# Layer-0 expert combine of one token tile moved from the vector engine to the scalar and GpSimd engines

A Trainium2 kernel in raw Bass, reviewed for correctness before it was run.

## The reference

~~~python
import math
import jax, jax.numpy as jnp
from jax import lax
import numpy as np
D_MODEL = 1024
BATCH = 1
SEQ = 512
DEPTH = 2
N_MIXERS = 2
RMS_EPS = 1e-6
NEG_INF = -1e30
A_HEADS = 16
A_KV_HEADS = 4
A_HEAD_DIM = D_MODEL // A_HEADS
A_WINDOW = 128
A_BLOCK = 128
A_IN = (A_HEADS + 2 * A_KV_HEADS) * A_HEAD_DIM
B_HEADS = 8
B_HEAD_DIM = D_MODEL // B_HEADS
B_CONV = 4
B_CHUNK = 64
B_IN = 4 * D_MODEL + 4 * B_HEADS
N_GROUPS = 4
EXPERTS_PER_GROUP = 8
N_EXPERTS = N_GROUPS * EXPERTS_PER_GROUP
TOP_K = 2
D_EXPERT = D_MODEL // 4
kernel_name = "hybrid_swa_gdn_hmoe_encoder"
def rmsnorm(x, g):
    xf = x.astype(jnp.float32)
    y = xf * lax.rsqrt(jnp.mean(xf * xf, axis=-1, keepdims=True) + RMS_EPS) * g.astype(jnp.float32)
    return y.astype(x.dtype)
def l2norm(x):
    return x * lax.rsqrt(jnp.sum(x * x, axis=-1, keepdims=True) + RMS_EPS)
def alibi_slopes(n_heads):
    return np.array([2.0 ** (-8.0 * (h + 1) / n_heads) for h in range(n_heads)], np.float32)
def windowed_attention(h, w_in, q_gain, k_gain, sink, w_out):
    B, S, _ = h.shape
    H, G, dh, BLK = A_HEADS, A_KV_HEADS, A_HEAD_DIM, A_BLOCK
    R = H // G
    nb = S // BLK
    proj = h @ w_in
    q, k, v = jnp.split(proj, [H * dh, (H + G) * dh], axis=-1)
    q = rmsnorm(q.reshape(B, S, H, dh), q_gain)
    k = rmsnorm(k.reshape(B, S, G, dh), k_gain)
    v = v.reshape(B, S, G, dh)
    qb = q.reshape(B, nb, BLK, G, R, dh)
    pad = ((0, 0), (BLK, BLK), (0, 0), (0, 0))
    kp = jnp.pad(k, pad).reshape(B, nb + 2, BLK, G, dh)
    vp = jnp.pad(v, pad).reshape(B, nb + 2, BLK, G, dh)
    kw = jnp.concatenate([kp[:, :-2], kp[:, 1:-1], kp[:, 2:]], axis=2)
    vw = jnp.concatenate([vp[:, :-2], vp[:, 1:-1], vp[:, 2:]], axis=2)
    scores = jnp.einsum('bnqgrd,bnkgd->bngrqk', qb, kw,
                        preferred_element_type=jnp.float32) * (dh ** -0.5)
    qi = np.arange(BLK)
    kj = np.arange(3 * BLK)
    dist = np.abs(BLK + qi[:, None] - kj[None, :]).astype(np.float32)
    s_abs = (np.arange(nb)[:, None] - 1) * BLK + kj[None, :]
    mask = (dist <= A_WINDOW)[None] & ((s_abs >= 0) & (s_abs < S))[:, None, :]
    slopes = alibi_slopes(H).reshape(G, R)
    alibi = -slopes[:, :, None, None] * dist[None, None]
    scores = jnp.where(mask[None, :, None, None], scores + alibi[None, None], NEG_INF)
    sink_b = sink.astype(jnp.float32).reshape(1, 1, G, R, 1, 1)
    m = jnp.maximum(jnp.max(scores, axis=-1, keepdims=True), sink_b)
    p = jnp.exp(scores - m)
    attn = p / (jnp.sum(p, axis=-1, keepdims=True) + jnp.exp(sink_b - m))
    out = jnp.einsum('bngrqk,bnkgd->bnqgrd', attn.astype(vw.dtype), vw)
    return out.reshape(B, S, H * dh) @ w_out
def short_conv(u, w):
    K, C = w.shape
    return lax.conv_general_dilated(u, w[:, None, :].astype(u.dtype), window_strides=(1,),
                                    padding=[(K // 2, K - 1 - K // 2)],
                                    dimension_numbers=('NWC', 'WIO', 'NWC'),
                                    feature_group_count=C)
def gated_delta_chunked(q, k, v, g, beta):
    B, H, S, dk = q.shape
    dv = v.shape[-1]
    C = B_CHUNK
    nc = S // C
    q = q * (dk ** -0.5)
    q, k, v = (t.reshape(B, H, nc, C, t.shape[-1]) for t in (q, k, v))
    g = g.reshape(B, H, nc, C)
    beta = beta.reshape(B, H, nc, C)
    gc = jnp.cumsum(g, axis=-1)
    tril = jnp.tril(jnp.ones((C, C), bool))
    strict = jnp.tril(jnp.ones((C, C), bool), -1)
    diff = gc[..., :, None] - gc[..., None, :]
    decay = jnp.where(tril, jnp.exp(jnp.where(tril, diff, 0.0)), 0.0)
    kb = k * beta[..., None]
    L = jnp.where(strict, jnp.einsum('bhnid,bhnjd->bhnij', kb, k) * decay, 0.0)
    a_mat = L + jnp.eye(C, dtype=L.dtype)
    rhs = jnp.concatenate([v * beta[..., None], kb * jnp.exp(gc)[..., None]], axis=-1)
    sol = lax.linalg.triangular_solve(a_mat, rhs, left_side=True, lower=True, unit_diagonal=True)
    u, w = sol[..., :dv], sol[..., dv:]
    intra = jnp.where(tril, jnp.einsum('bhnid,bhnjd->bhnij', q, k) * decay, 0.0)
    q_dec = q * jnp.exp(gc)[..., None]
    k_dec = k * jnp.exp(gc[..., -1:] - gc)[..., None]
    chunk_decay = jnp.exp(gc[..., -1])
    def step(state, xs):
        q_i, k_i, u_i, w_i, a_i, d_i = xs
        v_new = u_i - jnp.einsum('bhck,bhkv->bhcv', w_i, state)
        o_i = jnp.einsum('bhck,bhkv->bhcv', q_i, state) + jnp.einsum('bhcs,bhsv->bhcv', a_i, v_new)
        state = state * d_i[..., None, None] + jnp.einsum('bhck,bhcv->bhkv', k_i, v_new)
        return state, o_i
    xs = tuple(jnp.moveaxis(t, 2, 0) for t in (q_dec, k_dec, u, w, intra, chunk_decay))
    state0 = jnp.zeros((B, H, dk, dv), jnp.float32)
    _, o = lax.scan(step, state0, xs)
    return jnp.moveaxis(o, 0, 2).reshape(B, H, S, dv)
def gated_deltanet(h, w_in, conv_w, a_log, dt_bias, o_gain, w_out):
    B, S, D = h.shape
    H, dk = B_HEADS, B_HEAD_DIM
    proj = h @ w_in
    qkv, z, a, b = jnp.split(proj, [3 * D, 4 * D, 4 * D + 2 * H], axis=-1)
    qkv = jax.nn.silu(short_conv(qkv, conv_w))
    q, k, v = jnp.split(qkv, 3, axis=-1)
    def heads(t):
        return t.reshape(B, S, H, dk).transpose(0, 2, 1, 3).astype(jnp.float32)
    q, k, v = l2norm(heads(q)), l2norm(heads(k)), heads(v)
    a = a.astype(jnp.float32).reshape(B, S, 2, H).transpose(2, 0, 3, 1)
    b = b.astype(jnp.float32).reshape(B, S, 2, H).transpose(2, 0, 3, 1)
    A = jnp.exp(a_log.astype(jnp.float32))[:, None, :, None]
    g = -A * jax.nn.softplus(a + dt_bias.astype(jnp.float32)[:, None, :, None])
    beta = jax.nn.sigmoid(b)
    o_fwd = gated_delta_chunked(q, k, v, g[0], beta[0])
    def flip(t):
        return jnp.flip(t, axis=2)
    o_bwd = flip(gated_delta_chunked(flip(q), flip(k), flip(v), flip(g[1]), flip(beta[1])))
    o = (o_fwd + o_bwd).transpose(0, 2, 1, 3)
    o = rmsnorm(o, o_gain) * jax.nn.silu(z.reshape(B, S, H, dk).astype(jnp.float32))
    return o.reshape(B, S, D).astype(h.dtype) @ w_out
def hierarchical_moe(h, w_group, b_group, w_expert, b_expert, w_gate, w_up, w_down):
    B, S, D = h.shape
    t = h.reshape(B * S, D)
    g_logits = (t @ w_group).astype(jnp.float32) + b_group.astype(jnp.float32)
    g_prob, g_idx = lax.top_k(jax.nn.softmax(g_logits, axis=-1), 1)
    e_logits = ((t @ w_expert).astype(jnp.float32) + b_expert.astype(jnp.float32)
                ).reshape(-1, N_GROUPS, EXPERTS_PER_GROUP)
    e_sel = jnp.take_along_axis(e_logits, g_idx[:, :, None], axis=1)[:, 0]
    e_prob, e_idx = lax.top_k(jax.nn.softmax(e_sel, axis=-1), TOP_K)
    gate = g_prob * e_prob / jnp.sum(e_prob, axis=-1, keepdims=True)
    expert_id = g_idx * EXPERTS_PER_GROUP + e_idx
    combine = jnp.sum(jax.nn.one_hot(expert_id, N_EXPERTS, dtype=jnp.float32) * gate[..., None], axis=1)
    hid = jax.nn.silu(jnp.einsum('td,edf->tef', t, w_gate)) * jnp.einsum('td,edf->tef', t, w_up)
    hid = hid * combine[..., None].astype(hid.dtype)
    return jnp.einsum('tef,efd->td', hid, w_down).reshape(B, S, D)
def setup_inputs(seed: int = 0) -> dict:
    key = jax.random.key(seed)
    ks = jax.random.split(key, 24)
    n_a = (DEPTH + 1) // 2
    n_b = DEPTH // 2
    f32 = jnp.float32
    def nrm(k, shape, fan_in):
        return jax.random.normal(k, shape, f32) * fan_in ** -0.5
    def gain(k, shape):
        return 1.0 + 0.02 * jax.random.normal(k, shape, f32)
    dt = jnp.exp(jax.random.uniform(ks[12], (n_b, 2, B_HEADS), f32, math.log(1e-3), math.log(1e-1)))
    return {
        "x": jax.random.normal(ks[0], (BATCH, SEQ, D_MODEL), f32),
        "norm_mix": gain(ks[1], (DEPTH, D_MODEL)),
        "norm_ffn": gain(ks[2], (DEPTH, D_MODEL)),
        "attn_w_in": nrm(ks[3], (n_a, D_MODEL, A_IN), D_MODEL),
        "attn_q_gain": gain(ks[4], (n_a, A_HEAD_DIM)),
        "attn_k_gain": gain(ks[5], (n_a, A_HEAD_DIM)),
        "attn_sink": 0.5 * jax.random.normal(ks[6], (n_a, A_HEADS), f32),
        "attn_w_out": nrm(ks[7], (n_a, A_HEADS * A_HEAD_DIM, D_MODEL), A_HEADS * A_HEAD_DIM),
        "gdn_w_in": nrm(ks[8], (n_b, D_MODEL, B_IN), D_MODEL),
        "gdn_conv": nrm(ks[9], (n_b, B_CONV, 3 * D_MODEL), B_CONV),
        "gdn_a_log": jnp.log(jax.random.uniform(ks[10], (n_b, 2, B_HEADS), f32, 1.0, 16.0)),
        "gdn_dt_bias": dt + jnp.log(-jnp.expm1(-dt)),
        "gdn_o_gain": gain(ks[11], (n_b, B_HEAD_DIM)),
        "gdn_w_out": nrm(ks[13], (n_b, D_MODEL, D_MODEL), D_MODEL),
        "moe_w_group": nrm(ks[14], (DEPTH, D_MODEL, N_GROUPS), D_MODEL),
        "moe_b_group": 0.01 * jax.random.normal(ks[15], (DEPTH, N_GROUPS), f32),
        "moe_w_expert": nrm(ks[16], (DEPTH, D_MODEL, N_EXPERTS), D_MODEL),
        "moe_b_expert": 0.01 * jax.random.normal(ks[17], (DEPTH, N_EXPERTS), f32),
        "moe_w_gate": nrm(ks[18], (DEPTH, N_EXPERTS, D_MODEL, D_EXPERT), D_MODEL),
        "moe_w_up": nrm(ks[19], (DEPTH, N_EXPERTS, D_MODEL, D_EXPERT), D_MODEL),
        "moe_w_down": nrm(ks[20], (DEPTH, N_EXPERTS, D_EXPERT, D_MODEL), D_EXPERT),
    }
def reference(x, norm_mix, norm_ffn, attn_w_in, attn_q_gain, attn_k_gain, attn_sink, attn_w_out,
              gdn_w_in, gdn_conv, gdn_a_log, gdn_dt_bias, gdn_o_gain, gdn_w_out,
              moe_w_group, moe_b_group, moe_w_expert, moe_b_expert, moe_w_gate, moe_w_up, moe_w_down):
    for i in range(DEPTH):
        h = rmsnorm(x, norm_mix[i])
        j = i // N_MIXERS
        if i % N_MIXERS == 0:
            x = x + windowed_attention(h, attn_w_in[j], attn_q_gain[j], attn_k_gain[j],
                                       attn_sink[j], attn_w_out[j])
        else:
            x = x + gated_deltanet(h, gdn_w_in[j], gdn_conv[j], gdn_a_log[j], gdn_dt_bias[j],
                                   gdn_o_gain[j], gdn_w_out[j])
        h = rmsnorm(x, norm_ffn[i])
        x = x + hierarchical_moe(h, moe_w_group[i], moe_b_group[i], moe_w_expert[i], moe_b_expert[i],
                                 moe_w_gate[i], moe_w_up[i], moe_w_down[i])
    return x
_drawn_inputs = setup_inputs
def setup_inputs(seed=0):
    import zlib
    import numpy as np
    out = dict(_drawn_inputs(seed))
    spreads = {}
    factors = {'attn_k_gain': 2.669, 'gdn_o_gain': 2.962, 'moe_b_group': 2.872, 'attn_sink': 3.303}
    for name, (base, spread) in spreads.items():
        noise = np.random.default_rng([zlib.crc32(name.encode()), seed]).standard_normal(out[name].shape)
        drawn = base * np.exp(spread * noise) if base else spread * noise
        out[name] = __import__('jax').numpy.asarray(drawn.astype(out[name].dtype))
    for name, factor in factors.items():
        out[name] = (out[name] * factor).astype(out[name].dtype)
    return out
~~~

## The kernel before

This version passed the check below.

Parts that the change does not touch are left out, as marked.

~~~python
import numpy as np
import concourse.bass as bass
from concourse import mybir
from concourse.alu_op_type import AluOpType as ALU
from contextlib import ExitStack
F32 = mybir.dt.float32
F32R = mybir.dt.float32r
I32 = mybir.dt.int32
ACT = mybir.ActivationFunctionType
AX = mybir.AxisListType.X
P = 128
D = 1024
SEQ = 512
TT = SEQ // P
KC = D // P
EPS = 1e-6
PANEL = 512
A_HEADS, A_KV, A_DH = 16, 4, 64
A_IN = (A_HEADS + 2 * A_KV) * A_DH
BAND = 3 * P
SCORES = 12
FAR = 1e32
B_HEADS, B_DK = 8, 128
B_IN = 4 * D + 4 * B_HEADS
GROUPS, PER_GROUP = 4, 8
EXPERTS = GROUPS * PER_GROUP
F = D // 4
FC = F // P
SLOTS = 64
HALF = D // 2
PASSES = -(-SEQ // SLOTS)
ROWS = PASSES * SLOTS
NOBODY = 60000
RING = 3
AHEAD = 4
EARLY = 2
SLOT = (2 * KC * F) + FC * D
REPEL = -1e30
def build(nc, ap, out):
    ctx = ExitStack()
    with ctx:
        def sb(name, shape, dt=F32):
            return ctx.enter_context(nc.sbuf_tensor(name, shape, dt))
        def sem(name):
            return ctx.enter_context(nc.semaphore(name))
        def dram(name, shape):
            return nc.dram_tensor(name, shape, F32, kind="Internal").ap()
# ... lines 48 to 51 left out
        SHARED = (("ht", [P, KC, SEQ]), ("gain", [P, 2, D]), ("ring", [P, RING, SLOT]), ("arena", [P, 18432]))
        with ExitStack() as scope:
            ht, gain, ring, arena = [scope.enter_context(nc.sbuf_tensor(n, shape, F32)) for n, shape in SHARED]
# ... lines 55 to 64 left out
        bank = [ctx.enter_context(nc.psum_tensor(f"bank{i}", [P, PANEL], F32)) for i in range(8)]
# ... lines 66 to 83 left out
        GU_SLOTS, DN_SLOTS = 7, 8
# ... lines 85 to 87 left out
        PANELS_A = 5
        PAIR = 2 * KC * PANEL
        flat_ring = [v[:, :, :].rearrange("p r n -> p (r n)") for v in (ring, ring_r)]
        Q_AT = 17408 - 4096
        gain2 = arena[:, 17408:18432]
        SPLIT = (0, 1, 3, 4)
# ... lines 94 to 114 left out
        GB = PANELS_A
        PANELS = list(range(GB + 10))
        LOW_BY = {n: "pool" if GB < n < GB + 7 else "dve" for n in PANELS}
# ... lines 118 to 132 left out
        def split_gained_high(act, n, quarters=range(4)):
            for q in quarters:
                if q == 0:
                    act.wait_ge(panel_full[n % 2], 16 * (n // 2 + 1))
                for c in (2 * q, 2 * q + 1):
                    last = act.activation(panel(n, True, True)[:, c, :], panel(n)[:, c, :], ACT.Copy,
                                          scale=o_gain[:, c:c + 1])
                last.then_inc(panel_high, 1)
        def split_gained_low(dve, n, quarters=range(4)):
# ... lines 142 to 152 left out
        GU = 2 * KC * F
        ARENA_SLOT = 8960
        DN = FC * D
# ... lines 156 to 164 left out
        GU_LATE, DN_LATE = 3, 2
        GU_OF = [e % GU_SLOTS for e in range(EXPERTS - 4)] + [0, 3, 4, 5]
        DN_OF = [e % DN_SLOTS for e in range(EXPERTS - 1)] + [0]
# ... lines 168 to 176 left out
        CONSTS_IN, GDN_CONSTS_IN = 16 * 13, 16 * 25
# ... lines 178 to 182 left out
        TPN = [0, 2, 3, 5]
# ... lines 184 to 250 left out
        back = sem("back_sum")
        x_kept, x_again = sem("x_kept"), sem("x_again")
        def project_back_pe(pe, k, n, tpk):
            for half in range(2):
# ... lines 255 to 341 left out
        a = {n: sem("a_" + n) for n in (
            "proj", "proj_free", "squares", "sums", "roots", "unit", "qk_turned", "qk_copied",
            "scores", "biased", "bias", "negmax", "weights", "sink_less", "sink_w", "w_turned", "w_act", "w_dve",
            "values", "heads")}
        IN_ORDER = [2, 0, 1]
        UNITS_A, PAIRS_A = TT * A_HEADS, A_HEADS // 2
# ... lines 348 to 361 left out
        def attention_pe(pe):
# ... lines 363 to 386 left out
            for k in range(UNITS_A // 2 + 6):
                pair = (2 * k, 2 * k + 1)
                if pair[0] < UNITS_A:
                    pe.wait_ge(a["qk_copied"], 5 + pair_of(pair[0]))
                    if k:
                        pe.wait_ge(a["biased"], 2 * k - 1)
                    else:
                        pe.wait_ge(a["proj_free"], 8)
                    for u in pair:
                        head, n = head_of(u), block_of(u)
                        bs, o = blocks(n), A_DH * (head % 2)
# ... lines 398 to 485 left out
        def attention_dve(dve, o):
# ... lines 487 to 527 left out
            for G in range(UNITS_A // 4 + 3):
                for n in range(4):
                    u = 4 * G + n
                    if u < UNITS_A:
# ... lines 532 to 538 left out
                        dve.tensor_tensor_reduce(out=s_ring[:, u % SCORES, 0:w], in0=bank[u % 3][:, 0:w],
                                                 in1=bias_of(head)[:, at:at + w], scale=1.0, scalar=-3e38,
                                                 op0=ALU.add, op1=ALU.max,
                                                 accum_out=top[:, 0, u:u + 1]).then_inc(a["biased"], 1)
# ... lines 543 to 567 left out
        def normalise(dve, u, j, t):
            dve.wait_ge(a["roots"], u + 1)
            dve.wait_ge(a["proj_free"], u + 1)
            if j == 2:
# ... lines 572 to 588 left out
        def attention_pool(pool):
            def root(u):
                heads = 4 if u < 4 else 8
                pool.wait_ge(a["sums"], u + 1)
                pool.tensor_tensor(head_ss[:, u, 2, 0:heads], head_ss[:, u, 1, 0:heads], mhalf[:, 0:heads],
                                   ALU.pow).then_inc(a["roots"], 1)
            for u in range(8):
                root(u)
# ... lines 597 to 603 left out
        DIRS, LEVELS = 2, 7
        TOP, HB = LEVELS - 1, P // 2
        SIDES = (slice(0, HB), slice(HB, P))
        MASKS = 7
        MASKS_AT = 15360
# ... lines 609 to 674 left out
        y_out = ml.take(RING, HALF)
        y_in = [cut(2 * D * t, 2, D) for t in range(TT)]
        ml.at = 2 * D * TT
        logits = ml.take(TT, GROUPS + EXPERTS)
        oh_g = ml.take(TT, GROUPS)
        oh = ml.take(2, TT, EXPERTS)
        stat = ml.take(16, TT)
        g_exp = ml.take(TT, GROUPS)
        revs = ml.take(EXPERTS)
# ... lines 684 to 707 left out
        PER = dict(most=1, stored=16 * TT, routed=TT, logits=TT, pool_c=1, dve=2, exp_g=1, exp_e=1, onehots=1,
                   ranks=1, pos=1, placed=2 * TT, lists=1, idx=1, combined=TT)
        PER.update({n: EXPERTS for n in ("st", "turned", "xgt", "up", "silu", "hidden", "hid_turned", "hid_t",
                                         "y_sum", "y_copied")})
        s = {n: sem("moe_" + n) for n in PER}
        xg_full = [sem(f"xg_full{i}") for i in range(AHEAD)]
        y_stored = [sem(f"y_stored{i}") for i in range(RING)]
        y_back = x_in
        y_sent = x_in + gu_full[0:TT]
        Y_SENT = [16 + 32] * TT + [2 * 32 * GU_OF.count(i) for i in range(TT)]
        pick = dict(made=a["bias"], rows=a["sink_less"], kept=a["sink_w"])
        PICK = dict(made=A_HEADS, rows=PAIRS_A, kept=PAIRS_A)
# ... lines 720 to 813 left out
        LATE_DMA, LATE_WEIGHTS, LATE_STEPS, LATE = 16 * 4, 16 * 3, 11, EXPERTS * (PASSES - 1)
        STEP = dict(indices=2, turned=3, copied=4, gate_up=5, silu=6, hidden=7, hid_turned=8, hid_t=9, y=10,
# ... lines 816 to 938 left out
        def moe_act(act, l):
            act.wait_ge(s["dve"], 1 + l * PER["dve"])
            act.activation(g_exp, g_exp, ACT.Exp).then_inc(s["exp_g"], 1)
            act.wait_ge(s["dve"], 2 + l * PER["dve"])
            act.activation(stat[:, 6, :], stat[:, 5, :], ACT.Exp).then_inc(s["exp_e"], 1)
            act.wait_ge(s["idx"], 1 + l * PER["idx"])
            act.wait_ge(s["pool_c"], 1 + l * PER["pool_c"])
# ... lines 946 to 964 left out
        def moe_dve(dve, l, o):
# ... lines 966 to 968 left out
            def first_max(src, n, col, dst):
                o.step(dve.tensor_reduce(stat[:, col, :], src, AX, ALU.max))
                kk = key[:, :, 0:n]
                o.step(dve.tensor_tensor(kk, src, bc(stat[:, col, :], n), ALU.is_equal))
                o.step(dve.tensor_tensor(kk, kk, revs[:, 0:n].unsqueeze(1).to_broadcast([P, TT, n]), ALU.mult))
                o.step(dve.tensor_reduce(stat[:, 15, :], kk, AX, ALU.max))
                o.step(dve.tensor_tensor(dst, kk, bc(stat[:, 15, :], n), ALU.is_equal))
            dve.wait_ge(s["pool_c"], 1 + l * PER["pool_c"])
            dve.wait_ge(s["logits"], TT * (l + 1))
            first_max(lg, GROUPS, 0, oh_g)
            dve.tensor_tensor(g_exp, lg, bc(stat[:, 0, :], GROUPS), ALU.subtract).then_inc(s["dve"], 1)
            o.step(dve.tensor_scalar(oh_g, oh_g, -1.0, -REPEL, ALU.add, ALU.mult))
            e4 = "p t (g e) -> p t g e"
# ... lines 982 to 988 left out
            dve.tensor_tensor(oh_sum, oh[:, 0], oh[:, 1], ALU.add).then_inc(s["onehots"], 1)
            dve.tensor_tensor(stat[:, 5, :], stat[:, 2, :], stat[:, 1, :], ALU.subtract).then_inc(s["dve"], 1)
            for k in range(2):
                dve.tensor_tensor(entries[:, k].rearrange("p t (w e) -> p t w e", w=2),
# ... lines 993 to 995 left out
            dve.wait_ge(s["ranks"], 1 + l * PER["ranks"])
            found = bank[1][:, 0:TT * EXPERTS].rearrange("p (t n) -> p t n", t=TT)
            for k in range(2):
                last = dve.tensor_tensor(masked[:, k], found, oh[:, k], ALU.mult)
            o.step(last)
            o.step(dve.tensor_reduce(rank_f.rearrange("p k t -> p (k t)"), masked.rearrange("p k t e -> p (k t) e"),
                                     AX, ALU.add))
            for k in range(2):
                for t in range(TT):
                    dve.tensor_scalar(at_slot[:, k, t, :], slot_no, rank_f[:, k, t:t + 1], None, ALU.is_equal
                                      ).then_inc(s["placed"], 1)
            dve.wait_ge(s["placed"], (l + 1) * PER["placed"])
            for k in range(2):
                last = dve.tensor_tensor(picks[k].rearrange("p t (e n) -> p t e n", e=EARLY),
                                         at_slot[:, k, :, 0:SLOTS].unsqueeze(2).to_broadcast([P, TT, EARLY, SLOTS]),
                                         oh[:, k, :, 0:EARLY].unsqueeze(3).to_broadcast([P, TT, EARLY, SLOTS]),
                                         ALU.mult)
            o.step(last)
            dve.tensor_tensor(picks[0], picks[0], picks[1], ALU.add).then_inc(pick["made"], 1)
            o.step(dve.tensor_reduce(most_f, bank[1][:, TT * EXPERTS:(TT + 1) * EXPERTS], AX, ALU.max))
            dve.tensor_copy(most_i[:, :], most_f).then_inc(s["most"], 1)
            dve.wait_ge(s["lists"], 1 + l * PER["lists"])
            for w in range(2):
                last = dve.tensor_scalar(idx_i[:, w, :], bank[2][:, w * EXPERTS:(w + 1) * EXPERTS],
                                         first_of[:, w:w + 1], None, ALU.add)
            last.then_inc(s["idx"], 1)
            dve.wait_ge(pick["rows"], PICK["rows"] + 1 + l)
            dve.tensor_copy(xg[:, 0, HALF:D], pick_bank(1)[:, :]).then_inc(pick["kept"], 1)
            for k in range(2):
                last = dve.tensor_tensor(masked[:, k], oh[:, k], base.unsqueeze(1).to_broadcast([P, TT, EXPERTS]),
                                         ALU.mult)
            o.step(last)
            o.step(dve.tensor_reduce(pos_f.rearrange("p k t -> p (k t)"), masked.rearrange("p k t e -> p (k t) e"),
                                     AX, ALU.add))
            o.step(dve.tensor_tensor(pos_f, pos_f, rank_f, ALU.add))
            dve.tensor_copy(pos_i[:, :, :], pos_f).then_inc(s["pos"], 1)
            dve.wait_ge(s["exp_g"], 1 + l * PER["exp_g"])
            dve.wait_ge(s["exp_e"], 1 + l * PER["exp_e"])
            o.step(dve.tensor_reduce(stat[:, 7, :], g_exp, AX, ALU.add))
            o.step(dve.tensor_scalar(stat[:, 8, :], stat[:, 6, :], 1.0, None, ALU.add))
            o.step(dve.tensor_tensor(stat[:, 9, :], stat[:, 7, :], stat[:, 8, :], ALU.mult))
            o.step(dve.reciprocal(stat[:, 10, :], stat[:, 9, :]))
            o.step(dve.tensor_tensor(stat[:, 11, :], stat[:, 10, :], stat[:, 6, :], ALU.mult))
            def take_y(e):
                dve.wait_ge(s["y_sum"], e + 1 + l * PER["y_sum"])
                if e >= RING or l:
                    dve.wait_ge(y_stored[e % RING], 16 * (slot_uses(l, e % RING) + e // RING))
                dve.tensor_copy(y_out[:, e % RING, :], bank[3][:, :]).then_inc(s["y_copied"], 1)
            for e in range(EXPERTS):
                dve.wait_ge(s["silu"], e + 1 + l * PER["silu"])
                dve.tensor_tensor(hidden[:, e % RING, :], gated, bank[1][:, P:2 * P], ALU.mult
                                  ).then_inc(s["hidden"], 1)
                if e:
                    take_y(e - 1)
                dve.wait_ge(s["hid_turned"], e + 1 + l * PER["hid_turned"])
                dve.tensor_copy(hidden_t[:, e % RING, :], bank[2][:, 0:P]).then_inc(s["hid_t"], 1)
            take_y(EXPERTS - 1)
            def late(e, j, after):
                after(dma=2)
                dve.tensor_copy(idx_st[0:SLOTS, 0, :], late_f[0:SLOTS, :]).then_inc(late_step[l], 1)
                dve.tensor_scalar(idx_st[SLOTS:P, 0, :], late_f[SLOTS:P, :], 1.0, None, ALU.add
                                  ).then_inc(late_step[l], 1)
                after("silu")
                dve.tensor_tensor(hidden[:, 0, :], gated, bank[1][:, P:2 * P], ALU.mult).then_inc(late_step[l], 1)
                after("hid_turned")
                dve.tensor_copy(hidden_t[:, 0, :], bank[2][:, 0:P]).then_inc(late_step[l], 1)
                after("y")
                dve.tensor_copy(y_out[:, 0, :], bank[3][:, :]).then_inc(late_step[l], 1)
            late_passes(dve, l, None, late)
        def combine_best(dve, t, o):
            if t == 0:
                dve.wait_ge(x_again, 16 * TT)
            dve.wait_ge(y_back[t], 16 + 32)
            o.step(dve.scalar_tensor_tensor(out=x[:, t, :], in0=y_in[t][:, 0, :],
                                            scalar=stat[:, 10, t:t + 1], in1=x[:, t, :],
                                            op0=ALU.mult, op1=ALU.add))
        def combine_second(dve, t):
            dve.scalar_tensor_tensor(out=x[:, t, :], in0=y_in[t][:, 1, :],
                                     scalar=stat[:, 11, t:t + 1], in1=x[:, t, :],
                                     op0=ALU.mult, op1=ALU.add).then_inc(s["combined"], 1)
        def finish_dve(dve, o):
            dve.wait_ge(x_again, 16 * TT * 2)
            for k in range(2):
                for t in range(TT):
                    dve.wait_ge(y_sent[TT * k + t], Y_SENT[TT * k + t] + 16)
                    for c in (slice(0, D),) if (k, t) != (1, TT - 1) else (slice(0, HALF), slice(HALF, D)):
                        last = dve.scalar_tensor_tensor(out=x[:, t, c], in0=y_in[t][:, k, c],
                                                        scalar=stat[:, 10 + k, t:t + 1], in1=x[:, t, c],
                                                        op0=ALU.mult, op1=ALU.add)
                        if k:
                            last.then_inc(s["combined"], 1)
                        elif t == TT - 1:
                            o.step(last)
        def send_out(sp):
            for i in range(RING):
                sp.wait_ge(y_stored[i], 16 * slot_uses(2, i))
            for k in range(2):
                for t in range(TT):
                    r0 = k * SEQ + t * P
                    sp.dma_start(y_in[t][:, k, :], y_rows[1].rearrange("(r h) n -> r (h n)", h=2)[r0:r0 + P, :]
                                 ).then_inc(y_sent[TT * k + t], 16)
            for t in range(TT):
                halves = (slice(0, D),) if t < TT - 1 else (slice(0, HALF), slice(HALF, D))
                for i, c in enumerate(halves):
                    sp.wait_ge(s["combined"], TT + t + 1 + i)
                    sp.dma_start(out[0, t * P:(t + 1) * P, c], x[:, t, c]).then_inc(const_in, 16)
            sp.wait_ge(const_in, GDN_CONSTS_IN + 16 * (TT + 1))
        def read_back(sp, l):
            for i in range(RING):
                sp.wait_ge(y_stored[i], 16 * slot_uses(l + 1, i))
            for t in range(TT):
                for k in range(2):
                    r0 = k * SEQ + t * P
                    sp.dma_start(y_in[t][:, k, :], y_rows[l].rearrange("(r h) n -> r (h n)", h=2)[r0:r0 + P, :]
                                 ).then_inc(y_back[t], 16)
        def rows(w):
            return w.rearrange("(p c) n -> p c n", c=KC)
        HH, HALVES = 4, B_HEADS // 4
        CONV = 4
        CHANNELS = 3 * D // P
        gl = Layout()
        q_tr = gl.take(HH, SEQ)
        k_tr = gl.take(HH, SEQ)
        k_tok = gl.take(HH, TT, P)
        v_tok2 = gl.take(HH, TT, P)
        z_gate = cut(0, TT, D)
        ab_parts = arena_r[:, 12800:12800 + 2 * KC * 4 * B_HEADS].rearrange("p (w c n) -> p w c n", w=2, c=KC)
        state = gl.take(DIRS, HH * P)
        at0 = gl.at
        lm, lt_side = [[gl.take(HH, HB) for _ in range(2)] for _ in range(2)]
        w_buf, r_even = [[gl.take(HH, P) for _ in range(2)] for _ in range(2)]
        r_odd, s_low = [[gl.take(HH, HB) for _ in range(2)] for _ in range(2)]
        s_buf, st_buf = [[gl.take(HH, P) for _ in range(2)] for _ in range(2)]
        def sides_of(v, part=0):
            return flat_view(v)[:, part * HH * HB:(part + 1) * HH * HB].rearrange("p (h n) -> p h n", h=HH)
        w_low, top_sum = [[sides_of(v, part) for v in w_buf] for part in range(2)]
        st_of = [[sides_of(v, part) for v in st_buf] for part in range(2)]
        r_one = [r_odd, [sides_of(v, 1) for v in r_even]]
        def r_of(p, l):
            return r_one[p % 2] if l % 2 else [sides_of(v) for v in r_even]
        rhs_in, solved, q_part, e_own = w_buf, r_even, st_buf, st_buf
        ab_t = flat_view(st_buf[0])[0:4 * B_HEADS, :]
        def kept(hf, at):
            at = (GB + hf) % 2 * PAIR + at * HH * P
            return flat_ring[0][:, at:at + HH * P].rearrange("p (h n) -> p h n", h=HH)
        def a_kept(hf, c, d):
            return kept(hf, 2 * c + d)
        def m_kept(hf, c):
            return kept(hf, 2 * TT + c)
        def inverse_of(hf, d):
            return kept(hf, 3 * TT + d)
        def k_decayed(hf, d):
            return kept(hf, 3 * TT + DIRS + d)
        conv_l = Layout()
        conv_l.at = at0
        conv_acc = conv_l.take(2, SEQ)
        silu_out = conv_l.take(2, SEQ)
        sq = conv_l.take(SEQ)
        q_tok = conv_l.take(2, TT, P)
        assert conv_l.at <= gl.at
        o_square = cut(4 * D, 2, D)
# ... lines 1157 to 1169 left out
        NB = DIRS * B_HEADS
        g = {n: sem("gdn_" + n) for n in (
# ... lines 1172 to 1176 left out
            "zp", "zs", "ready")}
        g.update(taps=a["qk_copied"], osq=a["squares"], oss=a["unit"], ors=a["roots"])
        TAPS, OSQ, OSS, ORS = 12, 12, 12, 12
        def chunk(t, d):
            return t if d == 0 else TT - 1 - t
        PAIRED = ((0, TT - 1), (1, TT - 2))
# ... lines 1183 to 1224 left out
        UNITS = list(units())
        QUARTERS = [(), (0, 1), (2, 3), ()]
# ... lines 1227 to 1316 left out
        def to_tokens_pe(pe, unit):
            U = unit[0]
# ... lines 1319 to 1454 left out
        def gdn_act(act):
            for hf in range(HALVES):
                for unit in UNITS[12 * hf:12 * hf + 12]:
                    U = unit[0]
# ... lines 1459 to 1464 left out
                    if U >= 2:
                        act.wait_ge(g["silu"], U - 1)
                    act.activation(conv_acc[:, U % 2, :], bank[U % 4][:, :], ACT.Copy, scale=tap(2, unit)
                                   ).then_inc(g["u"], 1)
                    if U % 12 >= 1:
# ... lines 1470 to 1534 left out
        def channels_act(act, unit):
# ... lines 1536 to 1538 left out
            act.wait_ge(g["tc"], V + 1)
            act.activation((k_tr if w else q_tr)[:, h, :], bank[6 + U % 2][:, :], ACT.Copy,
                           scale=1.0 if w else B_DK ** -0.5).then_inc(g["kt"], 1)
        def exps_act(act, n, banks):
            hf, c = n // 4, chunk_of(n)
# ... lines 1544 to 1558 left out
        def inverse_act(act, p):
            first = p % 2 == 0
            for l in range(1, LEVELS):
                if l < TOP:
                    for slot in range(2):
                        act.wait_ge(g["r"], at_level(p, l, slot))
                        if l >= 2:
                            act.wait_ge(g["rb"], below_top(p, l - 1, slot))
                        act.activation(flat(r_of(p, l + 1)[slot]), flat(r_of(p, l)[slot]), ACT.Copy,
                                       scale=stay[:, l:l + 1]).then_inc(g["ra"], 1)
                for slot in range(2):
                    if l >= 2:
                        act.wait_ge(g["t"], at_level(p, l - 1, slot))
                        act.copy(flat(st_of[p % 2][slot]), bank[3 * slot + 2][:, 0:HH * HB]).then_inc(g["se"], 1)
                if l < TOP:
                    for slot in range(2):
                        act.activation(flat(s_low[slot]), flat(r_of(p, l)[slot]), ACT.Copy,
                                       scale=move[:, l:l + 1]).then_inc(g["rb"], 1)
                    if first and l == 1:
                        exps_act(act, 2 * p + 3, (6, 7))
# ... lines 1579 to 1592 left out
        def scan_act(act, hf, n):
            if n:
                for d in range(DIRS):
# ... lines 1596 to 1599 left out
                    for h in range(HH):
                        head = hf * HH + h
                        dst = hn[:, c, head * P:(head + 1) * P] if n == 1 else q_part[d][:, h, :]
                        last = act.activation(dst, bank[4 * d + 1][:, h * P:(h + 1) * P], ACT.Copy,
                                              scale=one("eg", c, hf, d, h))
                    last.then_inc(g["qc"], 1)
            for d in range(DIRS):
# ... lines 1607 to 1729 left out
        def gdn_dve(dve, o):
# ... lines 1731 to 1733 left out
            for hf in range(HALVES):
                for unit in UNITS[12 * hf:12 * hf + 12]:
                    U = unit[0]
# ... lines 1737 to 1941 left out
        def moe_sync(sp, l):
# ... lines 1943 to 1971 left out
            for t in range(TT):
                sp.dma_start(x[:, t, :], x_rows[l][t * P:(t + 1) * P, :]).then_inc(x_again, 16)
            def late(e, j, after):
                after()
# ... lines 1976 to 1978 left out
                    sp.dma_start(gu_home[GU_LATE][:, at:at + KC * F], src).then_inc(late_weights[l], 16)
                src = ap["moe_w_down"][l].rearrange("e (p c) n -> e p c n", c=FC)[bass.ds(e, 1)].squeeze(0)
                sp.dma_start(down(DN_LATE), src).then_inc(late_weights[l], 16)
            late_passes(sp, l, None, late)
        def load_constants(sp):
            sp.dma_start(gain[:, 1, :], ap["norm_ffn"][0:1, :].to_broadcast([P, D])).then_inc(gain_in[1], 16)
            sp.dma_start(sink, ap["attn_sink"].to_broadcast([P, A_HEADS])).then_inc(const_in, 16)
            for w, name in enumerate(("attn_q_gain", "attn_k_gain")):
                for two in range(2):
                    sp.dma_start(qk_gain[two * A_DH:(two + 1) * A_DH, w:w + 1],
                                  ap[name].rearrange("a d -> d a")).then_inc(const_in, 16)
            for l in range(2):
                sp.dma_start(router[:, l, :, 0:GROUPS], rows(ap["moe_w_group"][l])).then_inc(const_in, 16)
                sp.dma_start(router[:, l, :, GROUPS:], rows(ap["moe_w_expert"][l])).then_inc(const_in, 16)
                sp.dma_start(router_b[:, l, 0:GROUPS], ap["moe_b_group"][l:l + 1, :].to_broadcast([P, GROUPS])
                              ).then_inc(const_in, 16)
                sp.dma_start(router_b[:, l, GROUPS:], ap["moe_b_expert"][l:l + 1, :].to_broadcast([P, EXPERTS])
                              ).then_inc(const_in, 16)
        @block.sync
        def _(sp):
            for t in range(TT):
                sp.dma_start(x[:, t, :], ap["x"][0, t * P:(t + 1) * P, :]).then_inc(x_in[t], 16)
            for i, j in enumerate(IN_ORDER):
                load_panel(sp, i, rows(ap["attn_w_in"][0])[:, :, j * PANEL:(j + 1) * PANEL],
                           (a["proj"], 4) if i == 2 else None)
                if i == 1:
                    load_constants(sp)
            for j in range(2):
                load_panel(sp, 3 + j, rows(ap["attn_w_out"][0])[:, :, j * PANEL:(j + 1) * PANEL],
                           (a["proj"], 4 * j + 8))
                if j == 0:
                    sp.wait_ge(const_in, CONSTS_IN)
                    loads_gdn(sp)
            moe_first(sp, 0)
            moe_sync(sp, 0)
            w_in, w_out = rows(ap["gdn_w_in"][0]), rows(ap["gdn_w_out"][0])
            used = [(s["up"], 27), (s["y_sum"], 32)] + [(g["proj"], 4), (g["proj"], 8), (g["av"], 8), (g["proj"], 16)]
            for i in range(6):
                at = (i % 3) * D + (i // 3) * PANEL
                load_panel(sp, GB + i, w_in[:, :, at:at + PANEL], used[i])
                if i == 0:
                    read_back(sp, 0)
            for i in range(2):
                at = 3 * D + i * PANEL
                load_panel(sp, GB + 6 + i, w_in[:, :, at:at + PANEL], ((g["proj"], 20), (g["av"], 16))[i])
            moe_first(sp, 1)
            for i in range(2):
                load_panel(sp, GB + 8 + i, w_out[:, :, i * PANEL:(i + 1) * PANEL],
                           (g["zp"], 4 * i + 4))
            sp.dma_start(gain[:, 0, :], ap["norm_ffn"][1:2, :].to_broadcast([P, D])).then_inc(gain_in[1], 16)
            moe_sync(sp, 1)
            send_out(sp)
        @block.gpsimd
        def _(pool):
            o = Order(pool, chain["pool"])
            pool.memset(ident[:, :], 0.0)
            pool.memset(mhalf[:, :], -0.5)
            pool.memset(upper[:, :], 1.0)
            pool.memset(ones[:, :], 1.0)
            pool.iota(dist, [[-1, BAND]], base=P, channel_multiplier=1, allow_small_or_imprecise_dtypes=True)
            last = pool.memset(nobody[:, :], float(NOBODY))
            o.step(last)
            pool.affine_select(out=ident[:, :], in_=ident[:, :], compare_op=ALU.not_equal, fill=1.0, base=0,
                               pattern=[[-1, P]], channel_multiplier=1).then_inc(consts, 1)
            pool.affine_select(out=upper[:, :], in_=upper[:, :], compare_op=ALU.is_gt, fill=0.0, base=0,
                               pattern=[[1, P]], channel_multiplier=-1).then_inc(consts, 1)
            for t in range(TT):
                norm_root(pool, 0, t)
            pool.wait_ge(chain["dve"], 1)
            o.step(pool.affine_select(out=dist, in_=dist, compare_op=ALU.is_ge, fill=FAR, base=0,
                                      pattern=[[1, BAND]], channel_multiplier=-1))
            o.step(pool.affine_select(out=dist, in_=dist, compare_op=ALU.is_ge, fill=FAR, base=2 * P,
                                      pattern=[[-1, BAND]], channel_multiplier=1))
            attention_pool(pool)
            pool.wait_ge(a["heads"], PAIRS_A)
            masks_pool(pool, o)
            moe_constants(pool, 0, o)
            moe_pool(pool, 0, o)
            for t in range(TT):
                norm_root(pool, 2, t)
            gdn_pool(pool, o)
            moe_constants(pool, 1, o)
            moe_pool(pool, 1, o)
        @block.scalar
        def _(act):
            act.dma_start(gain[:, 0, :], ap["norm_mix"][0:1, :].to_broadcast([P, D])).then_inc(gain_in[0], 16)
            for t in range(TT):
                act.wait_ge(x_in[t], 16)
                square_rows(act, t)
            turn_act(act, 0, 0)
            split_high(act, 0, (0,))
            turn_act(act, 0, 1)
            split_high(act, 0, (1, 2, 3))
            turn_act(act, 0, 2)
            turn_act(act, 0, 3)
            act.wait_ge(const_in, CONSTS_IN)
            attention_act(act)
            act.wait_ge(a["heads"], PAIRS_A)
            for t in range(TT):
                turn_act(act, 1, t)
            project_back_act(act, 0, 1)
            moe_act(act, 0)
            act.wait_ge(s["y_sum"], EXPERTS)
            act.wait_ge(const_in, GDN_CONSTS_IN)
            act.copy(ab_parts[:, 0, :, :], ab_w[:, :, :]).then_inc(g["split"], 1)
            split_high(act, GB)
            for pair in range(2):
                for t in (2 * pair, 2 * pair + 1):
                    act.wait_ge(s["combined"], t + 1)
                    square_rows(act, t)
                for t in (2 * pair, 2 * pair + 1):
                    turn_act(act, 3, t)
            gdn_act(act)
            project_back_act(act, 1, 4)
            moe_act(act, 1)
        @block.tensor
        def _(pe):
            pe.wait_ge(consts, 2)
            for t in range(2):
                pe.wait_ge(ln["rows"], t + 1)
                turn_pe(pe, 0, t)
            attention_pe(pe)
            pe.wait_ge(a["heads"], PAIRS_A)
            for t in range(TT):
                turn_pe(pe, 1, t)
            project_back_pe(pe, 0, 3, 1)
            moe_pe(pe, 0)
            for t in range(2):
                pe.wait_ge(ln["rows"], 2 * TT + t + 1)
                turn_pe(pe, 3, t)
            for t in range(2):
                turned(pe, 3, t)
            for U in range(2):
                first_unit_half(pe, U)
            pe.wait_ge(ln["rows"], 2 * TT + 3)
            turn_pe(pe, 3, 2)
            first_unit_half(pe, 2)
            pe.wait_ge(ln["rows"], 2 * TT + 4)
            turn_pe(pe, 3, 3)
            first_unit_half(pe, 3)
            gdn_pe(pe)
            project_back_pe(pe, 1, GB + 8, 4)
            moe_pe(pe, 1)
        @block.vector
        def _(dve):
            o = Order(dve, chain["dve"])
            dve.wait_ge(chain["pool"], 1)
            norm_dve(dve, 0, 0)
            norm_dve(dve, 0, 1)
            turn_dve(dve, 0, 0)
            split_low(dve, 0, (0,))
            norm_dve(dve, 0, 2)
            split_low(dve, 0, (1,))
            turn_dve(dve, 0, 1)
            split_low(dve, 0, (2, 3))
            norm_dve(dve, 0, 3)
            turn_dve(dve, 0, 2)
            turn_dve(dve, 0, 3)
            dve.wait_ge(const_in, CONSTS_IN)
            attention_dve(dve, o)
            for t in range(TT):
                turn_dve(dve, 1, t)
            masks_dve(dve, o)
            project_back_dve(dve, 0, 1)
            moe_dve(dve, 0, o)
            dve.wait_ge(g["split"], 1)
            dve.tensor_tensor(ab_parts[:, 1, :, :], ab_w[:, :, :], ab_parts[:, 0, :, :].bitcast(F32), ALU.subtract
                              ).then_inc(g["split"], 1)
            split_low(dve, GB)
            for t in range(2):
                combine_best(dve, t, o)
                combine_second(dve, t)
            norm_dve(dve, 2, 0)
            combine_best(dve, 2, o)
            norm_dve(dve, 2, 1)
            turn_dve(dve, 3, 0)
            combine_second(dve, 2)
            turn_dve(dve, 3, 1)
            combine_best(dve, 3, o)
            combine_second(dve, 3)
            norm_dve(dve, 2, 2)
            norm_dve(dve, 2, 3)
            turn_dve(dve, 3, 2)
            turn_dve(dve, 3, 3)
            gdn_dve(dve, o)
            project_back_dve(dve, 1, 4)
            moe_dve(dve, 1, o)
            finish_dve(dve, o)
_OUT = ((1, SEQ, D), "float32")
def kernel(**inputs):
    import concourse.bacc as bacc
    from concourse.bass_utils import run_bass_kernel_spmd
    nc = bacc.Bacc("TRN2", target_bir_lowering=False, num_devices=1, dynamic_dma_scratch_size=8192)
    arrays, aps = {}, {}
    for name, value in inputs.items():
        value = np.ascontiguousarray(value)
        arrays["in_" + name] = value
        aps[name] = nc.dram_tensor("in_" + name, value.shape, mybir.dt.from_np(value.dtype),
                                   kind="ExternalInput").ap()
    out = nc.dram_tensor("out_0", _OUT[0], F32, kind="ExternalOutput").ap()
    build(nc, aps, out)
    done = run_bass_kernel_spmd(nc, [arrays], core_ids=[0])
    return done.results[0]["out_0"]
~~~

## The change

After the first MoE layer the vector engine combined all four token tiles, which held up the norm and transposes that open the GDN layer. The change takes tile 2 off that engine. The scalar engine multiplies its two gathered expert rows in place by the gates `stat[:, 10, t]` and `stat[:, 11, t]`, and GpSimd adds both terms into `x`. The handshake between the two reuses the attention semaphore `a["roots"]` above its final count of 12. The scalar engine squares tiles 2 and 3 once all four `combined` increments are in.

~~~diff
--- before.py
+++ after.py
@@ -1072,8 +1072,21 @@
         def combine_second(dve, t):
             dve.scalar_tensor_tensor(out=x[:, t, :], in0=y_in[t][:, 1, :],
                                      scalar=stat[:, 11, t:t + 1], in1=x[:, t, :],
                                      op0=ALU.mult, op1=ALU.add).then_inc(s["combined"], 1)
+        scaled, SCALED = a["roots"], 12
+        TERMS_TILE = 2
+        def scale_terms(act, t):
+            act.wait_ge(y_back[t], 16 + 32)
+            for k in range(2):
+                act.activation(y_in[t][:, k, :], y_in[t][:, k, :], ACT.Copy, scale=stat[:, 10 + k, t:t + 1]
+                               ).then_inc(scaled, 1)
+        def combine_scaled(pool, t, o):
+            pool.wait_ge(x_again, 16 * TT)
+            pool.wait_ge(scaled, SCALED + 1)
+            o.step(pool.tensor_tensor(x[:, t, :], x[:, t, :], y_in[t][:, 0, :], ALU.add))
+            pool.wait_ge(scaled, SCALED + 2)
+            pool.tensor_tensor(x[:, t, :], x[:, t, :], y_in[t][:, 1, :], ALU.add).then_inc(s["combined"], 1)
         def finish_dve(dve, o):
             dve.wait_ge(x_again, 16 * TT * 2)
             for k in range(2):
                 for t in range(TT):
@@ -2055,8 +2068,10 @@
             moe_constants(pool, 0, o)
             moe_pool(pool, 0, o)
             for t in range(TT):
                 norm_root(pool, 2, t)
+                if t == 1:
+                    combine_scaled(pool, TERMS_TILE, o)
             gdn_pool(pool, o)
             moe_constants(pool, 1, o)
             moe_pool(pool, 1, o)
         @block.scalar
@@ -2083,10 +2098,12 @@
             act.copy(ab_parts[:, 0, :, :], ab_w[:, :, :]).then_inc(g["split"], 1)
             split_high(act, GB)
             for pair in range(2):
                 for t in (2 * pair, 2 * pair + 1):
-                    act.wait_ge(s["combined"], t + 1)
+                    act.wait_ge(s["combined"], t + 1 if pair == 0 else TT)
                     square_rows(act, t)
+                if pair == 0:
+                    scale_terms(act, TERMS_TILE)
                 for t in (2 * pair, 2 * pair + 1):
                     turn_act(act, 3, t)
             gdn_act(act)
             project_back_act(act, 1, 4)
@@ -2148,12 +2165,10 @@
             for t in range(2):
                 combine_best(dve, t, o)
                 combine_second(dve, t)
             norm_dve(dve, 2, 0)
-            combine_best(dve, 2, o)
             norm_dve(dve, 2, 1)
             turn_dve(dve, 3, 0)
-            combine_second(dve, 2)
             turn_dve(dve, 3, 1)
             combine_best(dve, 3, o)
             combine_second(dve, 3)
             norm_dve(dve, 2, 2)
~~~

## The check

The check is the build for the chip, then a run in the instruction-level simulator with its race detector on. The run must end, and the outputs must be finite and agree with the reference within bounds. The ways it can end:

A. it passes
B. a data race: two accesses to the same memory (SBUF, PSUM or DRAM) that nothing orders, a PSUM bank conflict among them
C. a semaphore race: a wait that different increments can meet, or an increment or clear that is not ordered with a wait and can change what the wait sees
D. deadlock or hang: instructions wait on each other for ever, whether the build finds the cycle, the simulator stops, or the run times out
E. NaN or inf turns up in an output or on the way
F. wrong values: finite, but they differ from the reference by more than the check allows
G. a read of memory that was never written or still holds another tile's data, or an access out of bounds
H. the build refuses the kernel: no space, an operand or instruction that the hardware rules do not allow, or a check of the builder such as low-precision accumulation
I. the chip stops the program with an error

## The review, before the run

**Operands of the new scaling.** `scale_terms` waits `y_back[2] >= 48`, which is 16 from the first x load plus two read-back DMAs of 16, so both halves of `y_in[2]` have landed. The vector engine writes and steps `stat` rows 10 and 11 before its combines. The scalar engine has already waited for `combined >= 2`, so these reads are ordered. An in-place fp32 Copy with a `[P,1]` scale is legal.

**The adds on GpSimd.** `pool.wait_ge(x_again, 16 * TT)` covers the reload of `x`. The waits for 13 and 14 on `scaled` order each add after its term. `o.step` orders the second add after the first, which matters because both update `x[:, 2, :]`. All operands are in SBUF. The arithmetic only splits a multiply-add, so the numerics are safe.

**`s["combined"]` with two producers.** GpSimd can increment only after `scaled`, which the scalar engine raises after its waits for 1 and 2. Those waits can therefore be met only by vector tiles 0 and 1. Vector tile 3 and GpSimd tile 2 are unordered, but the next wait is for `TT` = 4 and needs both. The layer total is still 4, so `TT + t + 1 + i` in `send_out` still holds.

**Reader of `x[:, 2, :]`.** `norm_dve(dve, 2, 2)` now reads another engine's write. The expected path is GpSimd `combined`, then the scalar square, `norm_root(pool, 2, 2)` and the vector norm. That is ordered.

**Deadlock.** GpSimd runs the norm roots of tiles 0 and 1 before it blocks on `scaled`. The scalar engine issues the scaling before it blocks in `turn_act(act, 3, 0)`. The vector engine reaches tile 3 without needing tile 2. No cycle.

**Reuse of `y_in[2]` (arena 4096 to 6143).** `o_square = cut(4 * D, 2, D)` covers the same bytes. Its use comes in GDN, after the scalar engine's wait for 4 and the norms that depend on it.

**`a["roots"]`, the least trustworthy place.** In attention GpSimd raises it once per unit, 3 panels x 4 tiles = 12, so `SCALED = 12` is right for the new handshake. This semaphore already has a second user, however: `g.update(taps=a["qk_copied"], osq=a["squares"], oss=a["unit"], ors=a["roots"])`, with base `TAPS, OSQ, OSS, ORS = 12, 12, 12, 12`. GDN's output-norm roots count up from 12 on the same semaphore.

`scale_terms` now adds two increments before `gdn_pool` starts, so GDN begins at 14. The diff leaves `ORS` at 12. A consumer waiting for `ORS + 1` or `ORS + 2` is satisfied by the scalar engine's old increments, before any GDN root has been computed. A wait for `ORS + n` then guarantees only n - 2 roots. Even one wait for the full count would miss the last two.

The GDN consumer is not shown, but the names imply the chain square, sum, root, multiply. The `ors` wait is then the edge from the root write to the multiply that reads it. With that edge gone, the read of the root and its write on another engine are unordered. The multiplier can run as soon as its own earlier work is done, and the race detector should report the pair in SBUF.

A semaphore race is less likely. GpSimd waits for 14 before it goes on to its GDN roots, so the increments themselves are ordered; they simply mean the wrong thing. If the root storage was never written, the early read could surface first as a read of memory that was never written. Without the detector, stale roots would give wrong values.

Chances: A 7%, B 69%, C 10%, D 2%, E 3%, F 4%, G 4%, H 1%, I 0%.

Forecast: B

## The result

The version failed with a data race.

~~~text
RaceCondition: Single-core race (core 0)
READ(arena) without proper synchronization with prior op WRITE(arena) which is Pool instruction #326, but this READ is only synchronized with Pool instructions through #325.
Prior Instruction I-1475 :  PL TensorTensor wait:S[a_unit]>=13 out=[dt.float32@arena_set+18240:[[18432, 128], [1, 8]]] in=[dt.float32@arena_set+18208:[[18432, 128], [1, 8]], dt.float32@mhalf_set:[[32, 128], [1, 8]]] op=AluOpType.pow  update:S[a_roots]++1
Current Instruction I-13075 : DVE TensorTensor wait:S[a_roots]>=13 out=[dt.float32@hn_set:[[4096, 128], [1, 1024]]] in=[dt.float32@hn_set:[[4096, 128], [1, 1024]], dt.float32@arena_set+18240:[[18432, 128], [1, 8], [0, 128]]] op=AluOpType.mult  update:S[dve_chain]++1
~~~

## The repair

A later version passed the same check. Against the failing version:

~~~diff
--- before.py
+++ after.py
@@ -1067,19 +1067,19 @@
                 dve.wait_ge(x_again, 16 * TT)
             dve.wait_ge(y_back[t], 16 + 32)
             o.step(dve.scalar_tensor_tensor(out=x[:, t, :], in0=y_in[t][:, 0, :],
                                             scalar=stat[:, 10, t:t + 1], in1=x[:, t, :],
                                             op0=ALU.mult, op1=ALU.add))
         def combine_second(dve, t):
             dve.scalar_tensor_tensor(out=x[:, t, :], in0=y_in[t][:, 1, :],
                                      scalar=stat[:, 11, t:t + 1], in1=x[:, t, :],
                                      op0=ALU.mult, op1=ALU.add).then_inc(s["combined"], 1)
-        scaled, SCALED = a["roots"], 12
+        scaled, SCALED = a["negmax"], UNITS_A // 4
         TERMS_TILE = 2
         def scale_terms(act, t):
             act.wait_ge(y_back[t], 16 + 32)
             for k in range(2):
                 act.activation(y_in[t][:, k, :], y_in[t][:, k, :], ACT.Copy, scale=stat[:, 10 + k, t:t + 1]
                                ).then_inc(scaled, 1)
         def combine_scaled(pool, t, o):
             pool.wait_ge(x_again, 16 * TT)
             pool.wait_ge(scaled, SCALED + 1)
~~~

## Why

The fault is the choice of semaphore in `scaled, SCALED = a["roots"], 12`. `a["roots"]` is at 12 when attention ends, so the new handshake waits for 13 and 14, and those numbers are right for the handshake itself. But the same semaphore has a later user: `g.update(taps=a["qk_copied"], osq=a["squares"], oss=a["unit"], ors=a["roots"])`, with `TAPS, OSQ, OSS, ORS = 12, 12, 12, 12`. The roots of GDN's output norm count on from 12.

Before the change the count went as follows. Attention left 12, the first GDN root made it 13, and a reader waiting for 13 therefore waited for that root.

After the change, `scale_terms(act, TERMS_TILE)` runs in the scalar stream before `gdn_act(act)`. Its loop over `k` issues two activations, each with `.then_inc(scaled, 1)`, so the semaphore stands at 14 before any GDN root. GpSimd itself waits for 14 in `combine_scaled` ahead of `gdn_pool(pool, o)`. The first GDN root now raises the count from 14 to 15, while the readers still count from 12.

The tool's message shows exactly this pair. The prior instruction is the Pool `pow` that waits `S[a_unit]>=13`, which is `OSS` + 1. It writes 8 elements of the arena at 18240 and then does `S[a_roots]++1`. The current instruction is the vector multiply of `hn`, which reads those 8 elements broadcast over 128 columns and waits `S[a_roots]>=13`, which is `ORS` + 1.

The scalar engine's first scaling has already brought the semaphore to 13. The wait is therefore met without the root, and the read is ordered only through Pool instruction #325, while the write is #326. More generally, a wait for 12 + n now covers n - 2 GDN roots, and none where n is 1 or 2.

The repair changes one line: `scaled, SCALED = a["negmax"], UNITS_A // 4`. With `UNITS_A` = 4 x 16 = 64 the base is 16. This leaves `a["roots"]` at 12 when GDN starts, so 13 can again be reached only by the first GDN root. That cures the fault, because the missing edge from root to multiply is back.

`a["negmax"]` is not among the semaphores that the printed `g.update` and `pick` lines borrow a second time. The lines that raise it in attention are left out, so its final value of 16 is inferred. The name of the base, the group loop `for G in range(UNITS_A // 4 + 3)` and the passing run support it.

The rest of the change is untouched by the repair and passed with it: the in-place scaling, the two GpSimd adds, the scalar engine's wait for `TT`, and the two calls removed from the vector stream.

Raising `ORS` to 14 should work too if every GDN wait on the semaphore takes its base from that name; this was not run. The evidence does not settle which path orders the vector engine behind Pool #325. Nor does it show whether later reads would have raced as well, since one report alone is printed.

## On a chip

Yes, it could: the vector engine may multiply by arena bytes that the Pool root has not yet written, and `hn` would then hold wrong values with no error from the semaphores. This rests on the code and on the Trainium skill's page "Trainium Architecture — The Big Picture", which says that the engines run in parallel and synchronise only through semaphores; how often the timing would expose it was not run.

## The review in hindsight

The review was right in both cause and letter. The deciding step was to look past the new handshake for other users of its semaphore: "`scale_terms` now adds two increments before `gdn_pool` starts, so GDN begins at 14. The diff leaves `ORS` at 12."

It then named the lost edge, from the root's write to the multiply that reads it. The tool's pair bears this out: a Pool `pow`, and a vector multiply waiting for 13.

Its ground for putting a semaphore race lower also held. GpSimd waits for 14 before its GDN roots, so the increments are ordered and only their meaning has shifted. The `ors` wait itself is in left-out lines, and the review said so and inferred it from the names; the message confirms that inference.

## What to carry to other kernels

When a change borrows an existing semaphore above its final count, search for every other alias of that semaphore, not only the first user. For each later user with a fixed base, check that its waits still stand for the increments they were written for. Raising its base by the new increments or choosing another semaphore are two ways to mend it, and either needs the same search and a check that the new increments are ordered against the other users' increments and waits. A new handshake can be right in its own numbers and still let a later wait pass early, by as many increments as were added.
